# A change to a kernel

A Trainium2 kernel in Tile. Each change is traced through the code before it is run; then its result is given, and at the end why.

## The inputs

From the reference program:

~~~python
D_MODEL = 1024
BATCH = 1
SEQ = 1024
DEPTH = 1
CHUNK = 64
LEFT_CHUNKS = 8
BAND_CHUNKS = LEFT_CHUNKS + 1
BAND = BAND_CHUNKS * CHUNK
N_HEADS = 8
HEAD_DIM = 64
ATTN_WIDTH = N_HEADS * HEAD_DIM
MAX_REL = 128
N_REL = CHUNK + MAX_REL
ATTN_SCALE = 1.0 / math.sqrt(HEAD_DIM)
NEG_INF = -1e30
SSM_WIDTH = 512
SSM_GROUP = 16
SSM_GROUPS = SSM_WIDTH // SSM_GROUP
SSM_STATE = 64
DT_MIN = 0.001
DT_MAX = 0.1
NORM_EPS = 1e-6
IN_COLS = 4 * ATTN_WIDTH + 2 * SSM_WIDTH + 2 * D_MODEL
SPLITS = list(np.cumsum([ATTN_WIDTH, ATTN_WIDTH, ATTN_WIDTH, ATTN_WIDTH, SSM_WIDTH, SSM_WIDTH, D_MODEL])[:])
kernel_name = "hybrid_band_attn_s5_gated_block"
~~~

The reference program's inputs, by name, type and shape:

~~~text
x: float32 [1, 1024, 1024]
norm_gain: float32 [1, 1024]
w_in: float32 [1, 1024, 5120]
rel_bias: float32 [1, 8, 192]
ssm_a_re: float32 [1, 32, 64]
ssm_a_im: float32 [1, 32, 64]
ssm_log_dt: float32 [1, 32]
ssm_b_re: float32 [1, 32, 64, 16]
ssm_b_im: float32 [1, 32, 64, 16]
ssm_c_re: float32 [1, 32, 16, 64]
ssm_c_im: float32 [1, 32, 16, 64]
ssm_d: float32 [1, 512]
w_glu: float32 [1, 512, 1024]
b_glu: float32 [1, 1024]
w_attn_out: float32 [1, 512, 1024]
w_ssm_out: float32 [1, 512, 1024]
gate_bias: float32 [1, 2048]
w_out: float32 [1, 1024, 1024]
final_gain: float32 [1024]
~~~

## The kernel

This version passes the check below.

~~~python
import math
from contextlib import ExitStack
import concourse.bass as bass
import concourse.tile as tile
from concourse import mybir
from concourse._compat import with_exitstack
from concourse.masks import make_identity
F32 = mybir.dt.float32
F32R = mybir.dt.float32r
I32 = mybir.dt.int32
AF = mybir.ActivationFunctionType
ALU = mybir.AluOpType
PSUM = bass.MemoryType.PSUM
DRAM = bass.MemoryType.DRAM
P = 128
L = 1024
D = 1024
KT = D // P
HALF = 512
NH = 8
DH = 64
GC = 16
NS = 64
T8 = 8
NJ = L // T8
NP = 16
MAGIC = 12582912.0
RATE_SSM = 4.0
RATE_ATT = 1.0
ATT_ENG = [None, {mybir.EngineType.PE}, {mybir.EngineType.PE, mybir.EngineType.DVE}, {mybir.EngineType.PE, mybir.EngineType.DVE, mybir.EngineType.Activation}, {mybir.EngineType.PE, mybir.EngineType.Activation}]
FINE = 1
ATTM = 1
YP = 1
LAG = 2
STM = 1
SSMM = 0
SSM_STEPS = [10, 4, 4, 0, 2, 28, 22, 4]
XTB = 5
NU = 4
MV = 6
PLO = 1
PL = 1
PL0 = 1
NEWT = 1
NWARM = 20
HPV = 1
PATTERN = "STSTT"
VB = 8
NHOLD = 1
NPM = 3
NPB = 6
NGA = 5
WVP = 0
@with_exitstack
def trunk_kernel(ctx: ExitStack, tc: tile.TileContext, x, x_t, ng, w_m, w_v, bias, a_re, a_im, log_dt,
                 b_re, b_im, c_re, c_im, d_gc, w_glu, b_glu, w_ao, w_so, gate_b, w_out, fg, out):
    nc = tc.nc
    vec, act, pool, pe = nc.vector, nc.scalar, nc.gpsimd, nc.tensor
    const = ctx.enter_context(tc.tile_pool(name="const", bufs=1))
    h16 = ctx.enter_context(tc.tile_pool(name="h16", bufs=4))
    wp = ctx.enter_context(tc.tile_pool(name="wp", bufs=2))
    vp = ctx.enter_context(tc.tile_pool(name="vp", bufs=8))
    zp = ctx.enter_context(tc.tile_pool(name="zp", bufs=4))
    dr = ctx.enter_context(tc.tile_pool(name="dr", bufs=1, space=DRAM))
    ps_m = ctx.enter_context(tc.tile_pool(name="ps_m", bufs=NPM, space=PSUM))
    ps_2 = ctx.enter_context(tc.tile_pool(name="ps_2", bufs=5 - NPM, space=PSUM))
    ps_t = ctx.enter_context(tc.tile_pool(name="ps_t", bufs=2, space=PSUM))
    ps_v = ctx.enter_context(tc.tile_pool(name="ps_v", bufs=1, space=PSUM))
    def pm():
        return ps_m.tile([P, HALF], F32, tag="mm", name="mm")
    def pt():
        return ps_t.tile([P, HALF], F32, tag="pt", name="pt")
    ident = const.tile([P, P], F32, name="ident")
    make_identity(nc, ident)
    ones = const.tile([P, P], F32, name="ones")
    vec.memset(ones, 1.0)
    ng_c = const.tile([P, KT], F32, name="ng_c")
    wps = pt()
    for n in range(NWARM):
        pe.transpose(wps[:, :P], ident, ident)
    warm = const.tile([P, 1], F32, name="warm")
    vec.memset(warm, 0.0)
    act.activation(out=warm, in_=warm, func=AF.Sqrt)
    def tt(o, a, b, op, eng=None):
        (eng or vec).tensor_tensor(out=o, in0=a, in1=b, op=op)
    def ts(o, a, s1, op0, s2=None, op1=None, eng=None):
        if op1 is None:
            (eng or vec).tensor_scalar(out=o, in0=a, scalar1=s1, scalar2=None, op0=op0)
        else:
            (eng or vec).tensor_scalar(out=o, in0=a, scalar1=s1, scalar2=s2, op0=op0, op1=op1)
    def stt(o, a, s, b, op0, op1):
        vec.scalar_tensor_tensor(out=o, in0=a, scalar=s, in1=b, op0=op0, op1=op1)
    MUL, ADD, SUB = ALU.mult, ALU.add, ALU.subtract
    def split_hi(hi, src):
        act.activation(out=hi, in_=src, func=AF.Copy)
    def split_lo(lo, src, hi, eng=None):
        (eng or vec).tensor_tensor(out=lo, in0=src, in1=hi.bitcast(F32), op=SUB)
    def mm3(ps, lh, ll, rh, rl, first, last):
        pe.matmul(ps, lh, rh, start=first, stop=False)
        pe.matmul(ps, lh, rl, start=False, stop=False)
        pe.matmul(ps, ll, rh, start=False, stop=last)
    def rsqrt_mean(pool_, ss, n, eps, out=None):
        w = ss.shape[1]
        v = pool_.tile([P, 4], F32, tag="rs_v", name="rs_v")[:, :w]
        r = pool_.tile([P, 4], F32, tag="rs_r", name="rs_r")[:, :w]
        u = pool_.tile([P, 4], F32, tag="rs_u", name="rs_u")[:, :w]
        ts(v, ss, 1.0 / n, MUL, eps, ADD)
        vec.reciprocal(out=u, in_=v)
        act.activation(out=r, in_=u, func=AF.Sqrt)
        for _ in range(NEWT):
            if w == 1:
                stt(u, r, v, r, MUL, MUL)
            else:
                tt(u, r, r, MUL)
                tt(u, u, v, MUL)
            ts(u, u, -0.5, MUL, 1.5, ADD)
            o, r = r, r if out is None else out
            tt(r, o, u, MUL)
        return r
    def w_dma(src):
        def go():
            raw = wp.tile([P, D], F32, tag="w_raw", name="w_raw", bufs=1)
            nc.sync.dma_start(out=raw, in_=src)
            return raw
        return go
    def w_split(raw):
        hi = wp.tile([P, D], F32R, tag="w_hi", name="w_hi")
        lo = wp.tile([P, D], F32R, tag="w_lo", name="w_lo")
        split_hi(hi, raw)
        split_lo(lo, raw, hi)
        return hi.rearrange("p (k m) -> p k m", m=P), lo.rearrange("p (k m) -> p k m", m=P)
    class Stream:
        def __init__(self):
            self.w = None
            self.raw = None
        def start(self, task):
            self.w = task[1](task[0]())
        def run(self, tasks, after=None):
            for n, (_, _, run, ny) in enumerate(tasks):
                nxt = tasks[n + 1] if n + 1 < len(tasks) else after
                w, raw = self.w, None
                if nxt is not None:
                    with tc.high_priority():
                        raw = nxt[0]()
                for i, _ in enumerate(run(w)):
                    if i == max(ny // 2 - 1, 0) and nxt is not None:
                        with tc.high_priority():
                            self.w = nxt[1](raw)
                    yield
    stream = Stream()
    hT = []
    def proj(w, half):
        wh, wl = w
        ps = pm()
        sl = slice(half * HALF, (half + 1) * HALF)
        for k in range(KT):
            q, r = divmod(k, 4)
            mm3(ps, wh[:, k, :], wl[:, k, :], hT[0][q][:, r, sl], hT[1][q][:, r, sl], k == 0, k == KT - 1)
            if k % FINE == FINE - 1 and k < KT - 1:
                yield None
        yield ps
    def proj_task(src, evac):
        def run(w):
            for half in range(2):
                for ps in proj(w, half):
                    if ps is not None:
                        evac(half, ps)
                    yield
        return (w_dma(src), w_split, run, 2 * KT // FINE)
    def drive(main, back, rate):
        acc = 0.0
        for _ in main:
            acc += rate() if callable(rate) else rate
            while acc >= 1.0:
                next(back, None)
                acc -= 1.0
    sp = {}
    def ssm_params(tp, cpool):
        n2 = [P, NP]
        def ct(name, shape=n2):
            return cpool.tile(list(shape), F32, name=name)
        cnt = [0]
        blk = []
        def tmp(shape=n2, dt=F32):
            n = 1
            for z in shape[1:]:
                n *= z
            if not blk or cnt[0] + n > D:
                blk.append(tp.tile([P, D], F32, tag=("uu", "m", "el", "hs")[len(blk)], name="prm"))
                cnt[0] = 0
            v = blk[-1][:, cnt[0]:cnt[0] + n]
            cnt[0] += n
            if len(shape) == 3:
                v = v.rearrange("p (a b) -> p a b", a=shape[1])
            return v if dt == F32 else v.bitcast(dt)
        def exp_(o, xin):
            xc, k, r, p_, k1 = tmp(), tmp(), tmp(), tmp(), tmp()
            e1, e2 = tmp(n2, I32), tmp(n2, I32)
            ts(xc, xin, 173.0, ALU.min, -173.0, ALU.max)
            ts(k, xc, 1.4426950408889634, MUL, MAGIC, ADD)
            ts(k, k, -MAGIC, ADD)
            stt(r, k, -0.693359375, xc, MUL, ADD)
            stt(r, k, 2.12194440e-4, r, MUL, ADD)
            ts(p_, r, 1.0 / 5040.0, MUL)
            for c in (1.0 / 720, 1.0 / 120, 1.0 / 24, 1.0 / 6, 0.5, 1.0):
                stt(p_, p_, c, r, ADD, MUL)
            ts(k1, k, 0.5, MUL, MAGIC, ADD)
            ts(k1, k1, -MAGIC, ADD)
            tt(k, k, k1, SUB)
            ts(k1, k1, 127.0, ADD)
            ts(e1, k1, 8388608.0, MUL)
            ts(k, k, 127.0, ADD)
            ts(e2, k, 8388608.0, MUL)
            stt(o, p_, 1.0, e1.bitcast(F32), ADD, MUL)
            tt(o, o, e2.bitcast(F32), MUL)
        def cmul(orr, oi, ar, ai, br, bi, shape):
            t1, t2 = tmp(shape), tmp(shape)
            tt(t1, ar, br, MUL)
            tt(t2, ai, bi, MUL)
            tt(orr, t1, t2, SUB)
            t3, t4 = tmp(shape), tmp(shape)
            tt(t3, ar, bi, MUL)
            tt(t4, ai, br, MUL)
            tt(oi, t3, t4, ADD)
        lre, lim, ldt = tmp(), tmp(), tmp()
        bre, bim = tmp([P, NP, GC]), tmp([P, NP, GC])
        cre, cim = ct("c_re", [P, NP, GC]), ct("c_im", [P, NP, GC])
        for o, s in ((lre, a_re), (lim, a_im), (ldt, log_dt), (bre, b_re), (bim, b_im), (cre, c_re), (cim, c_im)):
            nc.scalar.dma_start(out=o, in_=s)
        dt, xr, mag, th = tmp(), tmp(), tmp(), tmp()
        exp_(dt, ldt)
        tt(xr, lre, dt, MUL)
        exp_(mag, xr)
        tt(th, lim, dt, MUL)
        k, r, r2, s, c = tmp(), tmp(), tmp(), tmp(), tmp()
        ts(k, th, 0.6366197723675814, MUL, MAGIC, ADD)
        ts(k, k, -MAGIC, ADD)
        stt(r, k, -1.5703125, th, MUL, ADD)
        stt(r, k, -4.8375129699707031e-4, r, MUL, ADD)
        stt(r, k, -7.5495243072509766e-8, r, MUL, ADD)
        stt(r, k, -2.5631600e-12, r, MUL, ADD)
        tt(r2, r, r, MUL)
        ts(s, r2, 2.7557319e-6, MUL)
        for cc in (-1.9841270e-4, 8.3333333e-3, -1.6666667e-1):
            stt(s, s, cc, r2, ADD, MUL)
        stt(s, s, 1.0, r, ADD, MUL)
        ts(c, r2, -2.7557319e-7, MUL)
        for cc in (2.4801587e-5, -1.3888889e-3, 4.1666667e-2, -0.5):
            stt(c, c, cc, r2, ADD, MUL)
        ts(c, c, 1.0, ADD)
        q, b2, sw, nsw, sg = tmp(), tmp(), tmp(), tmp(), tmp()
        ts(q, k, 0.25, MUL, -0.375, ADD)
        ts(q, q, MAGIC, ADD)
        ts(q, q, -MAGIC, ADD)
        stt(q, q, -4.0, k, MUL, ADD)
        ts(b2, q, 2.0, ALU.is_ge)
        stt(sw, b2, -2.0, q, MUL, ADD)
        ts(nsw, sw, -1.0, MUL, 1.0, ADD)
        cs, sn, t1, t2 = tmp(), tmp(), tmp(), tmp()
        tt(t1, s, nsw, MUL)
        tt(t2, c, sw, MUL)
        tt(sn, t1, t2, ADD)
        t3, t4 = tmp(), tmp()
        tt(t3, c, nsw, MUL)
        tt(t4, s, sw, MUL)
        tt(cs, t3, t4, ADD)
        ts(sg, b2, -2.0, MUL, 1.0, ADD)
        tt(sn, sn, sg, MUL)
        tt(sg, sw, b2, SUB)
        tt(sg, sg, sg, MUL)
        ts(sg, sg, -2.0, MUL, 1.0, ADD)
        tt(cs, cs, sg, MUL)
        pwr, pwi = ct("pwr", [P, 9, NP]), ct("pwi", [P, 9, NP])
        vec.memset(pwr[:, 0, :], 1.0)
        vec.memset(pwi[:, 0, :], 0.0)
        tt(pwr[:, 1, :], mag, cs, MUL)
        tt(pwi[:, 1, :], mag, sn, MUL)
        for n in (1, 2, 4):
            sh = [P, n, NP]
            cmul(pwr[:, n + 1:2 * n + 1, :], pwi[:, n + 1:2 * n + 1, :], pwr[:, 1:n + 1, :], pwi[:, 1:n + 1, :],
                 pwr[:, n:n + 1, :].broadcast_to(sh), pwi[:, n:n + 1, :].broadcast_to(sh), sh)
        nr, den, fr, fi = tmp(), tmp(), tmp(), tmp()
        ts(nr, pwr[:, 1, :], -1.0, ADD)
        ni = pwi[:, 1, :]
        tt(t1, lre, lre, MUL)
        tt(t2, lim, lim, MUL)
        tt(den, t1, t2, ADD)
        vec.reciprocal(out=den, in_=den)
        tt(t1, nr, lre, MUL)
        tt(t2, ni, lim, MUL)
        tt(fr, t1, t2, ADD)
        tt(fr, fr, den, MUL)
        tt(t3, ni, lre, MUL)
        tt(t4, nr, lim, MUL)
        tt(fi, t3, t4, SUB)
        tt(fi, fi, den, MUL)
        bbr, bbi = ct("bbr", [P, NP, GC]), ct("bbi", [P, NP, GC])
        sh = [P, NP, GC]
        cmul(bbr, bbi, fr.unsqueeze(2).broadcast_to(sh), fi.unsqueeze(2).broadcast_to(sh), bre, bim, sh)
        m8 = ct("m8")
        tt(m8, mag, mag, MUL)
        tt(m8, m8, m8, MUL)
        tt(m8, m8, m8, MUL)
        mur, mui = ct("mur", [P, 7, NP]), ct("mui", [P, 7, NP])
        def sqr(orr, oi, ar, ai):
            u1, u2, u3 = tmp(), tmp(), tmp()
            tt(u1, ar, ar, MUL)
            tt(u2, ai, ai, MUL)
            stt(u3, ar, 2.0, ai, MUL, MUL)
            g = tmp()
            tt(g, u1, u2, ADD)
            ts(g, g, -1.0, MUL, 2.0, ADD)
            tt(u1, u1, u2, SUB)
            tt(orr, u1, g, MUL)
            tt(oi, u3, g, MUL)
        x1, y1, x2, y2 = tmp(), tmp(), tmp(), tmp()
        sqr(x1, y1, cs, sn)
        sqr(x2, y2, x1, y1)
        sqr(mur[:, 0, :], mui[:, 0, :], x2, y2)
        for n in range(1, 7):
            sqr(mur[:, n, :], mui[:, n, :], mur[:, n - 1, :], mui[:, n - 1, :])
        dsb = ct("dsb", [GC, 2 * NP])
        nc.scalar.dma_start(out=dsb, in_=d_gc)
        ddg = ct("ddg", [GC, 2 * NP, GC])
        sh = [GC, 2 * NP, GC]
        tt(ddg, ident[:GC, :GC].unsqueeze(1).broadcast_to(sh), dsb.unsqueeze(2).broadcast_to(sh), MUL)
        sp.update(cre=cre, cim=cim, pwr=pwr, pwi=pwi, bbr=bbr, bbi=bbi, m8=m8, mur=mur, mui=mui, ddg=ddg)
    u_dr = [dr.tile([T8, P, NJ], F32, name=f"u_dr{b}") for b in range(4)]
    y_dr = [dr.tile([T8, P, NJ], F32, name=f"y_dr{b}") for b in range(4)]
    k_dr = [dr.tile([GC, 8, 2 * T8 - 1, GC], F32, name=f"k_dr{b}") for b in range(4)]
    def steps(n):
        for _ in range(SSM_STEPS[n]):
            yield
    def ssm_batch(b, sb, u_ready):
        pr = slice(4 * b, 4 * b + 4)
        v4 = "p a (t c) -> p a t c"
        def tmp(shape, i):
            z = sb.tile([P, 4 * 9 * GC], F32, tag=f"tmp{i}", name=f"tmp{i}")
            n = 1
            for s in shape[1:]:
                n *= s
            v = z[:, :n]
            if len(shape) == 4:
                return v.rearrange("p (a b c) -> p a b c", a=shape[1], b=shape[2])
            return v.rearrange("p (a b) -> p a b", a=shape[1])
        def cmul(orr, oi, ar, ai, br, bi, shape, conj=False):
            t1, t2 = tmp(shape, 0), tmp(shape, 1)
            tt(t1, ar, br, MUL)
            tt(t2, ai, bi, MUL)
            tt(orr, t1, t2, ADD if conj else SUB)
            t3, t4 = tmp(shape, 0), tmp(shape, 1)
            tt(t3, ai, br, MUL)
            tt(t4, ar, bi, MUL)
            tt(oi, t3, t4, SUB if conj else ADD)
        sh = [P, 4, T8, GC]
        er = sb.tile([P, 4, T8 * GC], F32, tag="er", name="er")
        ei = sb.tile([P, 4, T8 * GC], F32, tag="ei", name="ei")
        lam = [sp[n][:, 0:T8, pr].rearrange("p t g -> p g t").unsqueeze(3).broadcast_to(sh) for n in ("pwr", "pwi")]
        bb = [sp[n][:, pr, :].unsqueeze(2).broadcast_to(sh) for n in ("bbr", "bbi")]
        cmul(er.rearrange(v4, c=GC), ei.rearrange(v4, c=GC), lam[0], lam[1], bb[0], bb[1], sh)
        sh = [P, 4, 9, GC]
        qr = sb.tile([P, 4, 9 * GC], F32, tag="rr", name="qr")
        qi = sb.tile([P, 4, 9 * GC], F32, tag="ri", name="qi")
        lam = [sp[n][:, :, pr].rearrange("p t g -> p g t").unsqueeze(3).broadcast_to(sh) for n in ("pwr", "pwi")]
        cc = [sp[n][:, pr, :].unsqueeze(2).broadcast_to(sh) for n in ("cre", "cim")]
        cmul(qr.rearrange(v4, c=GC), qi.rearrange(v4, c=GC), lam[0], lam[1], cc[0], cc[1], sh)
        yield from steps(0)
        el = sb.tile([P, 4, 2, 2, NS], F32, tag="el", name="el")
        for hp in range(2):
            tp = pt().rearrange("p (a g r s) -> p a g r s", a=2, g=2, r=2)
            for a in range(2):
                for ri_, e in enumerate((er, ei)):
                    pe.transpose(tp[:, a, :, ri_, :], e[:, 2 * hp + a, :], ident)
            act.copy(out=el[:, 2 * hp:2 * hp + 2], in_=tp)
        qs = sb.tile([P, 4, 2, 9 * GC], F32, tag="qs", name="qs")
        bs = sb.tile([P, 4, 2, GC], F32, tag="bs", name="bs")
        for g in range(2):
            src = slice(64 * g, 64 * g + 64)
            act.copy(out=qs[0:64, :, g, :], in_=qr[src])
            act.mul(out=qs[64:128, :, g, :], in_=qi[src], mul=-1.0)
            act.copy(out=bs[0:64, :, g, :], in_=sp["bbr"][src, pr, :])
            act.copy(out=bs[64:128, :, g, :], in_=sp["bbi"][src, pr, :])
        yield from steps(2)
        kt = sb.tile([GC, 8, T8, GC], F32, tag="hs", name="kt")
        for hp in range(2):
            kp = pt()
            for i in range(4):
                a, g = 2 * hp + i // 2, i % 2
                pe.matmul(kp[:GC, i * P:(i + 1) * P], bs[:, a, g, :], qs[:, a, g, 0:P], start=True, stop=True)
            act.copy(out=kt[:, 4 * hp:4 * hp + 4].rearrange("c g t k -> c (g t k)"), in_=kp[:GC])
        tt(kt[:, :, 0, :], kt[:, :, 0, :], sp["ddg"][:, 8 * b:8 * b + 8, :], ADD)
        m = sb.tile([P, 8, T8, GC], F32, tag="m", name="m")
        nc.gpsimd.dma_start(out=k_dr[b][:, :, T8 - 1:, :], in_=kt)
        for r in range(T8):
            nc.gpsimd.dma_start(out=m[r * GC:(r + 1) * GC], in_=k_dr[b][:, :, r:r + T8, :])
        yield from steps(7)
        while not u_ready():
            yield
        uu = sb.tile([P, 8, NJ], F32, tag="uu", name="uu")
        nc.sync.dma_start(out=uu, in_=u_dr[b].rearrange("s (c g) j -> (s c) g j", g=8))
        tr = sb.tile([P, 4, NJ], F32, tag="tr", name="tr")
        ti = sb.tile([P, 4, NJ], F32, tag="ti", name="ti")
        vec.memset(tr[:, :, 0:1], 1.0)
        vec.memset(ti[:, :, 0:1], 0.0)
        for lv in range(7):
            n = 1 << lv
            sh = [P, 4, n]
            cmul(tr[:, :, n:2 * n], ti[:, :, n:2 * n], tr[:, :, 0:n], ti[:, :, 0:n],
                 sp["mur"][:, lv, pr].unsqueeze(2).broadcast_to(sh), sp["mui"][:, lv, pr].unsqueeze(2).broadcast_to(sh), sh)
        yield from steps(1)
        pe2 = [ps_2.tile([P, 4, NJ], F32, tag="s", name="b2") for _ in range(2)]
        for g in range(2):
            for a in range(4):
                pe.matmul(pe2[g][:, a, :], el[:, a, g].rearrange("p r s -> p (r s)"), uu[:, 2 * a + g, :],
                          start=True, stop=True)
        er = sb.tile([P, 4, NJ], F32, tag="er", name="sr")
        ei = sb.tile([P, 4, NJ], F32, tag="ei", name="si")
        for g in range(2):
            d = slice(64 * g, 64 * g + 64)
            act.copy(out=er[d], in_=pe2[g][0:64])
            act.copy(out=ei[d], in_=pe2[g][64:128])
        rr = sb.tile([P, 4, NJ], F32, tag="rr", name="rr")
        ri = sb.tile([P, 4, NJ], F32, tag="ri", name="ri")
        vec.memset(rr[:, :, 0:1], 0.0)
        vec.memset(ri[:, :, 0:1], 0.0)
        n = NJ - 1
        cmul(rr[:, :, 1:], ri[:, :, 1:], er[:, :, :n], ei[:, :, :n], tr[:, :, 1:], ti[:, :, 1:], [P, 4, n], conj=True)
        fr = sb.tile([P, 4, NJ], F32, tag="er", name="fr")
        fi = sb.tile([P, 4, NJ], F32, tag="ei", name="fi")
        for a in range(4):
            m8 = sp["m8"][:, 4 * b + a:4 * b + a + 1].broadcast_to([P, NJ])
            for o, i_ in ((fr, rr), (fi, ri)):
                vec.tensor_tensor_scan(out=o[:, a, :], data0=m8, data1=i_[:, a, :], initial=0.0, op0=MUL, op1=ADD)
        cmul(rr, ri, fr, fi, tr, ti, [P, 4, NJ])
        yield from steps(6)
        hs = sb.tile([P, 4, 2, NJ], F32, tag="hs", name="hs")
        for g in range(2):
            src = slice(64 * g, 64 * g + 64)
            act.copy(out=hs[0:64, :, g, :], in_=rr[src])
            act.copy(out=hs[64:128, :, g, :], in_=ri[src])
        yield from steps(3)
        yt = sb.tile([P, 8, NJ], F32, tag="yt", name="yt")
        for hp in range(2):
            py = pt()
            for i in range(4):
                a, g = 2 * hp + i // 2, i % 2
                o = py[:, i * P:(i + 1) * P]
                pe.matmul(o, m[:, 2 * a + g].rearrange("p t c -> p (t c)"), uu[:, 2 * a + g, :], start=True, stop=False)
                pe.matmul(o, qs[:, a, g, GC:], hs[:, a, g, :], start=False, stop=True)
            act.activation(out=yt[:, 4 * hp:4 * hp + 4, :].rearrange("p g j -> p (g j)"), in_=py, func=AF.Gelu_apprx_tanh)
        nc.sync.dma_start(out=y_dr[b].rearrange("t (c g) j -> (t c) g j", g=8), in_=yt)
        yield from steps(4)
    V, za = [], [None] * 4
    sb_cm = tc.tile_pool(name="ssm", bufs=1, side="right")
    sb = sb_cm.__enter__()
    xp_cm = tc.tile_pool(name="xp", bufs=1, side="right")
    xp = xp_cm.__enter__()
    xt = {}
    def load_x(i):
        a = vp.tile([P, D], F32, tag="v", name="x")
        nc.sync.dma_start(out=a, in_=x[i * P:(i + 1) * P, :])
        xt[i] = a
    xts = {}
    def load_xt(i, whole=True):
        xts[i] = vp.tile([P, KT, P], F32, tag="v", name="xt") if i == 5 else xp.tile([P, KT, P], F32, tag="xt", name="xt", bufs=XTB)
        if whole:
            nc.sync.dma_start(out=xts[i], in_=x_t[i])
    def load_xt_half(i, q):
        nc.sync.dma_start(out=xts[i][:, 4 * q:4 * q + 4, :], in_=x_t[i][:, 4 * q:4 * q + 4, :])
    wv, wv_h, wv_l = [], [], []
    def load_wv(i):
        raw = vp.tile([P, 2, HALF], F32, tag="v", name="wv_raw")
        nc.sync.dma_start(out=raw, in_=w_v[:, 2 * i:2 * i + 2, :])
        wv.append(raw)
    def new_wv(i):
        p_, t = (wp, ("w_hi", "w_lo")) if i < 2 else (zp, ("z", "z"))
        wv_h.append(p_.tile([P, 2, HALF], F32R, tag=t[0], name="wv_hi"))
        wv_l.append(p_.tile([P, 2, HALF], F32R, tag=t[1], name="wv_lo"))
    def hi_wv(i, j=slice(0, 2)):
        split_hi(wv_h[i][:, j, :], wv[i][:, j, :])
    def lo_wv(i, j=slice(0, 2), eng=None):
        split_lo(wv_l[i][:, j, :], wv[i][:, j, :], wv_h[i][:, j, :], eng)
    for j in range(2):
        hT.append([h16.tile([P, 4, L], F32R, tag="h16", name=f"hT{j}{q}") for q in range(2)])
    last_norm, last_sq = [None], [None]
    groups = {}
    def squares(tiles):
        g = groups[tiles] = xp.tile([P, 4], F32, tag="ss", name="ss", bufs=2)
        for j, i in enumerate(tiles):
            a = xt.pop(i)
            last_sq[0] = act.activation(out=a, in_=a, func=AF.Square, accum_out=g[:, j:j + 1])
    def root(tiles):
        n = len(tiles)
        inv = xp.tile([P, 4], F32, tag="inv" + str(tiles[0]), name="inv")[:, :n]
        rsqrt_mean(xp, groups[tiles][:, :n], D, 1e-6, inv)
        dg = xp.tile([P, 3, P], F32, tag="dg", name="dg")
        for j, i in enumerate(tiles):
            invs[i] = inv[:, j:j + 1]
            ts(dg[:, j, :], ident, inv[:, j:j + 1], MUL)
        groups[tiles] = dg
    bcs = {}
    def bcast(tiles):
        n = len(tiles)
        bc = pt()
        pe.matmul(bc[:, :n * P], ones, groups[tiles][:, :n, :].rearrange("p a b -> p (a b)"), start=True, stop=True)
        for j, i in enumerate(tiles):
            bcs[i] = bc[:, j * P:(j + 1) * P]
    def gain(i, q, eng=None):
        xg = xts[i][:, 4 * q:4 * q + 4, :]
        tt(xg, xg, ng_c[:, 4 * q:4 * q + 4].unsqueeze(2).broadcast_to([P, 4, P]), MUL, eng or pool)
    def half_x(i, q):
        return xts[i][:, 4 * q:4 * q + 4, :]
    def scale(i, q, bc):
        xg = half_x(i, q)
        last_norm[0] = vec.tensor_tensor(out=xg, in0=xg, in1=bc.unsqueeze(1).broadcast_to([P, 4, P]), op=MUL)
    def hi_h(i, q):
        split_hi(hT[0][q][:, :, i * P:(i + 1) * P], half_x(i, q))
    def lo_h(i, q, eng=None):
        sl = slice(i * P, (i + 1) * P)
        split_lo(hT[1][q][:, :, sl], half_x(i, q), hT[0][q][:, :, sl], eng)
    invs = [None] * KT
    def gains(i):
        gain(i, 0)
        gain(i, 1)
    def norm(i, eng=None):
        scale(i, 0, bcs[i])
        scale(i, 1, bcs[i])
        hi_h(i, 0)
        hi_h(i, 1)
        lo_h(i, 0, eng)
        lo_h(i, 1, eng)
    def v_prod(ps, i, k):
        sl = slice(i * P, (i + 1) * P)
        q, r = divmod(k, 4)
        mm3(ps, hT[0][q][:, r, sl], hT[1][q][:, r, sl], wv_h[k // 2][:, k % 2, :], wv_l[k // 2][:, k % 2, :],
            k == 0, k == KT - 1)
    def v_evac(ps, i):
        vt = vp.tile([P, NH, 2, DH], F32R, tag="v", name="vt")
        pv = ps.rearrange("p (h d) -> p h d", h=NH)
        if i < NU:
            act.activation(out=vt[:, :, 0, :], in_=pv, func=AF.Copy, scale=invs[i])
            stt(vt[:, :, 1, :], pv, invs[i], vt[:, :, 0, :].bitcast(F32), MUL, SUB)
        else:
            split_hi(vt[:, :, 0, :], pv)
            split_lo(vt[:, :, 1, :], pv, vt[:, :, 0, :])
        V.append(vt)
    def v_tile(i):
        ps = pm()
        for k in range(KT):
            v_prod(ps, i, k)
            yield
        v_evac(ps, i)
        yield
    def z_task(dst, i, src):
        def evac(half, ps):
            if half == 0:
                dst[i] = zp.tile([P, L], F32, tag="z", name="z")
            act.activation(out=dst[i][:, half * HALF:(half + 1) * HALF], in_=ps, func=AF.Silu)
        return proj_task(src, evac)
    u_done = [False] * 4
    def u_task(b):
        box = {}
        def evac(half, ps):
            if half == 0:
                box["us"] = sb.tile([P, T8, NJ], F32, tag="yt", name="us")
            us = box["us"]
            act.copy(out=us[:, :, half * 64:half * 64 + 64],
                     in_=ps.rearrange("c (j s) -> c s j", s=T8)[:, ::-1, :])
            if half == 1:
                nc.sync.dma_start(out=u_dr[b].rearrange("s p j -> p s j"), in_=us)
                u_done[b] = True
        return proj_task(w_m[b], evac)
    def ssm_all():
        yield from steps(5)
        zero = sb.tile([GC, 8, T8 - 1, GC], F32, tag="hs", name="zero")
        pool.memset(zero, 0.0)
        with tc.issue_after(last_sq[0].ins):
            for b in range(4):
                nc.scalar.dma_start(out=k_dr[b][:, :, 0:T8 - 1, :], in_=zero)
        for b in range(4):
            yield from ssm_batch(b, sb, lambda: u_done[b])
    qk_pools = [None, None]
    pairs = {}
    qk_done = set()
    def qk_tasks(p):
        hs = pairs[p] = [{}, {}]
        def evac_q(half, ps):
            if half == 0:
                bp = qk_pools[p % 2]
                ql = bp.tile([P, L], F32R, tag="blk", name="ql")
                for e in range(2):
                    hs[e]["ql"] = ql
                    hs[e]["qq"] = bp.tile([P, L], F32R, tag="blk", name="qq")
                    hs[e]["k2"] = bp.tile([P, L], F32R, tag="blk", name="k2")
            sl = slice(half * HALF, (half + 1) * HALF)
            for e in range(2):
                own, oth = slice(64 * e, 64 * e + 64), slice(64 - 64 * e, 128 - 64 * e)
                qq, ql = hs[e]["qq"], hs[e]["ql"]
                act.activation(out=qq[own, sl], in_=ps[own], func=AF.Copy, scale=0.125)
                act.activation(out=qq[oth, sl], in_=ps[own], func=AF.Copy, scale=0.125)
                stt(ql[own, sl], ps[own], 0.125, qq[own, sl].bitcast(F32), MUL, SUB)
        def evac_k(half, ps):
            sl = slice(half * HALF, (half + 1) * HALF)
            for e in range(2):
                own, oth = slice(64 * e, 64 * e + 64), slice(64 - 64 * e, 128 - 64 * e)
                k2 = hs[e]["k2"]
                act.activation(out=k2[own, sl], in_=ps[own], func=AF.Copy)
                tt(k2[oth, sl], ps[own], k2[own, sl].bitcast(F32), SUB)
            if half == 1:
                qk_done.add(p)
        return [proj_task(w_m[8 + 2 * p], evac_q), proj_task(w_m[9 + 2 * p], evac_k)]
    nc.scalar.dma_start(out=ng_c, in_=ng)
    u_tasks = [u_task(b) for b in range(4)]
    back = None
    ET = mybir.EngineType
    load_xt(0, False)
    load_xt(1, False)
    load_xt_half(0, 0)
    load_wv(0)
    load_xt_half(1, 0)
    load_wv(1)
    load_xt_half(0, 1)
    load_xt_half(1, 1)
    load_wv(2)
    load_wv(3)
    load_xt(2)
    load_x(0)
    load_x(1)
    load_xt(3)
    load_x(4)
    load_xt(4)
    load_x(2)
    load_x(3)
    load_x(5)
    load_xt(5)
    load_x(6)
    for i in range(4):
        new_wv(i)
    with tc.manual_schedule(engines={ET.PE, ET.DVE, ET.Activation, ET.Pool}) if STM else ExitStack():
        def head(i, q, eng=None):
            if eng != 0:
                gain(i, q, eng)
            hi_h(i, q)
            lo_h(i, q)
        gain(0, 0, vec)
        hi_h(0, 0)
        lo_h(0, 0)
        hi_wv(0, slice(0, 1))
        lo_wv(0, slice(0, 1))
        hi_wv(0, slice(1, 2))
        lo_wv(0, slice(1, 2))
        head(1, 0)
        pss = [pm(), pm()]
        for k in (0, 1):
            v_prod(pss[0], 0, k)
        for k in (0, 1):
            v_prod(pss[1], 1, k)
        hi_wv(1)
        lo_wv(1)
        for i in range(2):
            for k in (2, 3):
                v_prod(pss[i], i, k)
        head(0, 1)
        head(1, 1)
        for j in (2, 3):
            hi_wv(j)
            lo_wv(j)
            for i in range(2):
                for k in (2 * j, 2 * j + 1):
                    v_prod(pss[i], i, k)
    vps = pss + [None] * 6
    slow = pool if PLO else None
    todo = {
        (2, 0): lambda: (head(2, 0), head(2, 1)),
        (2, 1): lambda: (squares((0, 1)), root((0, 1)), gains(3), v_evac(vps[0], 0), v_evac(vps[1], 1), load_x(7), load_xt(6), load_xt(7)),
        (2, 6): lambda: (head(3, 0, 0), head(3, 1, 0)),
        (3, 0): lambda: (bcast((0, 1)), gains(4), squares((4,)), root((4,))),
        (3, 3): lambda: (bcast((4,)), norm(4), squares((2, 3, 5)), norm(0, slow), root((2, 3, 5))),
        (4, 4): lambda: (bcast((2, 3, 5)), gains(5), v_evac(vps[2], 2), norm(5), v_evac(vps[3], 3), norm(1, slow)),
        (5, 0): lambda: (squares((6, 7)), root((6, 7)), v_evac(vps[4], 4)),
        (5, 4): lambda: (bcast((6, 7)), gains(6), norm(6), norm(2, slow), gains(7)),
        (6, 0): lambda: (norm(7), v_evac(vps[5], 5), norm(3, slow)),
    }
    def products(i):
        for k in range(KT):
            f = todo.pop((i, k), None)
            if f:
                f()
            if k == 0:
                vps[i] = pm()
            v_prod(vps[i], i, k)
    with tc.manual_schedule(engines={ET.PE}) if STM else ExitStack():
        for i in range(2, MV):
            products(i)
    for i in range(MV, KT):
        if i == KT - 1:
            first_raw = u_tasks[0][0]()
            stream.w = u_tasks[0][1](first_raw)
        products(i)
    for i in range(6, KT):
        v_evac(vps[i], i)
    for f in todo.values():
        f()
    xp_cm.__exit__(None, None, None)
    with tc.issue_after(last_norm[0].ins), tc.issue_after(last_sq[0].ins):
        ssm_params(sb, sb)
    back = ssm_all()
    z_tasks = [z_task(za, m, w_m[4 + m]) for m in range(4)]
    qk0_cm = tc.tile_pool(name="blk0", bufs=5)
    qk_pools[0] = qk0_cm.__enter__()
    zs_dr = [dr.tile([P, L], F32, name=f"zs_dr{m}") for m in range(4)]
    def zs_task(m):
        box = {}
        def evac(half, ps):
            if half == 0:
                box["z"] = qk_pools[0].tile([P, L], F32, tag="blk", name="zst")
            z = box["z"]
            act.activation(out=z[:, half * HALF:(half + 1) * HALF], in_=ps, func=AF.Silu)
            if half == 1:
                nc.sync.dma_start(out=zs_dr[m], in_=z)
        return proj_task(w_m[16 + m], evac)
    tasks = u_tasks + z_tasks + [zs_task(m) for m in range(4)] + qk_tasks(0)
    nxt = qk_tasks(1)
    with tc.manual_schedule(engines=ATT_ENG[SSMM]) if SSMM else ExitStack():
        drive(stream.run(tasks, nxt[0]), back, RATE_SSM * FINE / 4)
        for _ in back:
            pass
    sb_cm.__exit__(None, None, None)
    qk1_cm = tc.tile_pool(name="blk1", reuse_waits="tile", bufs=5)
    qk_pools[1] = qk1_cm.__enter__()
    at_cm = tc.tile_pool(name="at", reuse_waits="tile", bufs=2)
    at = at_cm.__enter__()
    def load_bias(h):
        bt = at.tile([P, 640], F32, tag="bias", name="bias")
        nc.sync.dma_start(out=bt, in_=bias[h])
        pool.memset(bt[0:64, 576:640], -1e30)
        pool.memset(bt[64:128, 0:64], -1e30)
        return bt
    def scores(h, i, bt, probs):
        hd = pairs[h // 2][h % 2]
        e = h % 2
        own = slice(64 * e, 64 * e + 64)
        nk = min(i, 4) + 1
        w, k0 = nk * P, (i - nk + 1) * P
        qsl = slice(i * P, (i + 1) * P)
        nb, cw = (2, w // 2) if nk == 5 else (1, w)
        pr = at.tile([P, 640], F32, tag="p", name="p", bufs=NPB)
        mx = at.tile([P, 2], F32, tag="mx", name="mx", bufs=4)
        sm = at.tile([P, 1], F32, tag="sm", name="sm", bufs=4)
        for c in range(nb):
            ps = ps_2.tile([P, HALF], F32, tag="s", name="s")[:, :cw]
            ksl = slice(k0 + c * cw, k0 + (c + 1) * cw)
            pe.matmul(ps, hd["qq"][:, qsl], hd["k2"][:, ksl], start=True, stop=False)
            pe.matmul(ps, hd["ql"][own, qsl], hd["k2"][own, ksl], start=False, stop=True)
            vec.tensor_tensor_reduce(out=pr[:, c * cw:(c + 1) * cw], in0=ps,
                                     in1=bt[:, 640 - w + c * cw:640 - w + (c + 1) * cw],
                                     scale=1.0, scalar=-3.0e38, op0=ADD, op1=ALU.max, accum_out=mx[:, c:c + 1])
        if nb == 2:
            ts(mx[:, 0:1], mx[:, 0:1], mx[:, 1:2], ALU.max, -1.0, MUL)
        else:
            ts(mx[:, 0:1], mx[:, 0:1], -1.0, MUL)
        act.activation(out=pr[:, :w], in_=pr[:, :w], func=AF.Exp, bias=mx[:, 0:1], accum_out=sm)
        vec.reciprocal(out=sm, in_=sm)
        pool.tensor_scalar(out=pr[:, :w], in0=pr[:, :w], scalar1=sm, scalar2=1.0, op0=MUL, op1=MUL)
        probs[h, i] = pr
    last_turn, last_act = [None], [None]
    class Values:
        def __init__(self):
            self.turned = []
        def turn(self, h, i, blocks, first, last):
            if first:
                self.po = ps_v.tile([P, HALF], F32, tag="pv", name="pv")
            tp = pt()
            n = 0
            for kt_, qs_ in blocks:
                for q in qs_:
                    k = kt_ - max(q - 4, 0)
                    last_turn[0] = pe.transpose(tp[:, n:n + P], probs[h, q][:, k * P:(k + 1) * P], ident).ins
                    n += P
            th = at.tile([P, HALF], F32R, tag="th", name="th", bufs=PL + 1)
            tl = at.tile([P, HALF], F32R, tag="tl", name="tl", bufs=PL + 1)
            with tc.high_priority(HPV):
                split_hi(th[:, :n], tp[:, :n])
                split_lo(tl[:, :n], tp[:, :n], th[:, :n])
            self.turned.append((h, i, blocks, self.po, first, last, th, tl))
        def prod(self):
            h, i, blocks, po, first, last, th, tl = self.turned.pop(0)
            c0 = 0
            for n, (kt_, qs_) in enumerate(blocks):
                w = len(qs_) * P
                o = po[:, (qs_[0] % 4) * P:(qs_[0] % 4) * P + w]
                lhs = V[kt_][:, h].rearrange("p r d -> p (r d)")
                cs = slice(c0, c0 + w)
                c0 += w
                pe.matmul(o, lhs, th[:, cs], start=first and n == 0, stop=False)
                pe.matmul(o, lhs, tl[:, cs], start=False, stop=last and n == len(blocks) - 1)
            if last:
                own = slice(64 * (h % 2), 64 * (h % 2) + 64)
                z = za[h // 2]
                sl = slice((i // 4) * HALF, (i // 4 + 1) * HALF)
                y = at.tile([P, HALF], F32, tag="y", name="y", bufs=1)
                last_act[0] = act.copy(out=y[own], in_=po[64:128]).ins
                tt(y[own], po[0:64], y[own], ADD)
                tt(z[own, sl], z[own, sl], y[own], MUL, pool if YP else vec)
    gb = const.tile([P, 2 * KT], F32, name="gb")
    nc.scalar.dma_start(out=gb, in_=gate_b)
    bg = const.tile([P, KT], F32, name="bg")
    nc.scalar.dma_start(out=bg, in_=b_glu)
    mg = [None] * KT
    def ga_task(m, bp):
        def evac(half, ps):
            if half == 0:
                mg[m] = bp().tile([P, L], F32, tag="blk", name="mg")
            o = mg[m][:, half * HALF:(half + 1) * HALF]
            act.activation(out=o, in_=ps, func=AF.Identity, bias=gb[:, m:m + 1])
        return proj_task(w_m[20 + m], evac)
    ga = [ga_task(m, lambda: qk_pools[0]) for m in range(5)] + [ga_task(m, lambda: qk_pools[1]) for m in range(5, KT)]
    probs = {}
    bts = {}
    def turns(i):
        if i == 0:
            return [[(0, [0, 1]), (1, [1])]]
        if i == 2:
            return [[(0, [2, 3]), (1, [2, 3])], [(2, [2, 3]), (3, [3])]]
        return [[(i - 3, [i, i + 1]), (i - 2, [i, i + 1])], [(i - 1, [i, i + 1]), (i, [i, i + 1])],
                [(i - 4, [i]), (i + 1, [i + 1])]]
    def attention():
        vals = Values()
        def score(u):
            for q in range(2):
                h, i = u // 4, 2 * (u % 4) + q
                if h not in bts:
                    bts[h] = load_bias(h)
                scores(h, i, bts[h], probs)
                yield
        def value(u):
            h, i = u // 4, 2 * (u % 4)
            gr = turns(i)
            for n, g in enumerate(gr):
                vals.turn(h, i, g, i % 4 == 0 and n == 0, i % 4 == 2 and n == len(gr) - 1)
                yield
            for q in range(2):
                del probs[h, i + q]
        for u in range(4 * NH + LAG):
            sc = score(u) if u < 4 * NH else iter(())
            va = value(u - LAG) if u >= LAG else iter(())
            while u < 4 * NH and u // 8 not in qk_done:
                yield
            for c in PATTERN:
                if c == "S":
                    if next(sc, sc) is not sc:
                        yield
                else:
                    if next(va, va) is not va:
                        yield
                    if len(vals.turned) > PL - 1 + (c == "T" and PL0):
                        vals.prod()
                        yield
            for _ in va:
                assert False
            for _ in sc:
                assert False
        while vals.turned:
            vals.prod()
            yield
    att = attention()
    tasks = nxt
    man = tc.manual_schedule(engines=ATT_ENG[ATTM]) if ATTM else ExitStack()
    with man:
        for p in range(4):
            nxt = qk_tasks(p + 2) if p < 2 else ga[:NGA] if p < 3 else ga[NGA:NGA + 1] + [None]
            units = 52 + (-14 if p == 0 else 14 if p == 3 else 0) * LAG / 2
            drive(stream.run(tasks, nxt[0]), att, RATE_ATT * units / (len(tasks) * 2 * KT / FINE))
            tasks = nxt
        for _ in att:
            pass
    at_cm.__exit__(None, None, None)
    rest_cm = tc.tile_pool(name="rest", reuse_waits="tile", bufs=2)
    rest = rest_cm.__enter__()
    def split_y(raws):
        hs, ls = [], []
        for r in raws:
            hi = vp.tile([P, L], F32R, tag="v", name="y_hi")
            lo = vp.tile([P, L], F32R, tag="v", name="y_lo")
            split_hi(hi, r)
            split_lo(lo, r, hi)
            hs.append(hi)
            ls.append(lo)
        return hs, ls
    def o_dma(src):
        def go():
            raw = rest.tile([P, HALF], F32, tag="o_raw", name="o_raw")
            nc.sync.dma_start(out=raw, in_=src)
            return raw
        return go
    def o_split(raw):
        hi = rest.tile([P, HALF], F32R, tag="o_hi", name="o_hi")
        lo = rest.tile([P, HALF], F32R, tag="o_lo", name="o_lo")
        split_hi(hi, raw)
        split_lo(lo, raw, hi)
        return hi.rearrange("p (k m) -> p k m", m=P), lo.rearrange("p (k m) -> p k m", m=P)
    def o_task(src, y, evac):
        def run(w):
            yh, yl = y
            for half in range(2):
                ps = pm()
                sl = slice(half * HALF, (half + 1) * HALF)
                for k in range(4):
                    mm3(ps, w[0][:, k, :], w[1][:, k, :], yh[k][:, sl], yl[k][:, sl], k == 0, k == 3)
                evac(half, ps)
                yield
        return (o_dma(src), o_split, run, 2)
    def a_task(m, y):
        def evac(half, ps):
            sl = slice(half * HALF, (half + 1) * HALF)
            with tc.issue_after(last_act[0]):
                act.activation(out=mg[m][:, sl], in_=mg[m][:, sl], func=AF.Sigmoid)
            tt(mg[m][:, sl], ps, mg[m][:, sl], MUL)
        return o_task(w_ao[m], y, evac)
    def gs_tasks(m, y):
        sgs = {}
        def evac_g(half, ps):
            sgs[half] = rest.tile([P, HALF], F32, tag="sg", name="sg", bufs=6)
            act.activation(out=sgs[half], in_=ps, func=AF.Sigmoid, bias=gb[:, KT + m:KT + m + 1])
        def evac(half, ps):
            sl = slice(half * HALF, (half + 1) * HALF)
            tt(sgs[half], ps, sgs[half], MUL)
            tt(mg[m][:, sl], mg[m][:, sl], sgs[half], ADD)
        return [proj_task(w_m[28 + m], evac_g), o_task(w_so[m], y, evac)]
    ya, ys = [[], []], [[], []]
    zs = [None] * 4
    yg = [[], []]
    def glu_tasks(m):
        sgs = {}
        def evac_b(half, ps):
            sgs[half] = rest.tile([P, HALF], F32, tag="sg", name="sg", bufs=6)
            act.activation(out=sgs[half], in_=ps, func=AF.Sigmoid, bias=bg[:, 4 + m:5 + m])
        def evac_a(half, ps):
            sl = slice(half * HALF, (half + 1) * HALF)
            if half == 0:
                zs[m] = zp.tile([P, L], F32, tag="z", name="zs")
                nc.sync.dma_start(out=zs[m], in_=zs_dr[m])
            stt(sgs[half], ps, bg[:, m:m + 1], sgs[half], ADD, MUL)
            tt(zs[m][:, sl], zs[m][:, sl], sgs[half], MUL)
        return [o_task(w_glu[4 + m], yg, evac_b), o_task(w_glu[m], yg, evac_a)]
    gs = [gs_tasks(m, ys) for m in range(KT)]
    glu = [t for m in range(4) for t in glu_tasks(m)]
    seq = ga[NGA:] + [a_task(m, ya) for m in range(KT)] + [gs[0][0]]
    tail = [gs[1][0]]
    for m in range(KT):
        tail.append(gs[m][1])
        if m + 2 < KT:
            tail.append(gs[m + 2][0])
    hs, ls = split_y(za)
    ya[0].extend(hs)
    ya[1].extend(ls)
    gen = stream.run(seq, glu[0])
    for _ in range(4 * KT // FINE):
        if NHOLD:
            with tc.issue_after(last_turn[0]):
                next(gen)
        else:
            next(gen)
    for _ in gen:
        pass
    for b in range(4):
        yr = rest.tile([P, T8, NJ], F32, tag="yr", name="yr")
        nc.sync.dma_start(out=yr, in_=y_dr[b].rearrange("t p j -> p t j"))
        src = yr.rearrange("c t j -> c j t")
        hi = vp.tile([P, L], F32R, tag="v", name="g_hi")
        lo = vp.tile([P, L], F32R, tag="v", name="g_lo")
        v3 = "c (j t) -> c j t"
        split_hi(hi.rearrange(v3, t=T8), src)
        split_lo(lo.rearrange(v3, t=T8), src, hi.rearrange(v3, t=T8))
        yg[0].append(hi)
        yg[1].append(lo)
    for _ in stream.run(glu, tail[0]):
        pass
    hs, ls = split_y(zs)
    ys[0].extend(hs)
    ys[1].extend(ls)
    wo_h, wo_l = [None] * KT, [None] * KT
    big = []
    def load_wo(k):
        raw = rest.tile([P, D], F32, tag="yr", name="wo_raw")
        nc.sync.dma_start(out=raw, in_=w_out[k * P:(k + 1) * P, :])
        if k < 2:
            hi, lo = (zp.tile([P, D], F32R, tag="z", name="wo_z") for _ in range(2))
        elif k < 3:
            hi, lo = (qk_pools[1].tile([P, D], F32R, tag="blk", name="wo_b") for _ in range(2))
        else:
            if not big:
                big.extend(h16.tile([P, 4, D], F32R, tag="h16", name="wo_h") for _ in range(4))
            j = k - 3
            hi, lo = big[j // 4][:, j % 4, :], big[2 + j // 4][:, j % 4, :]
        split_hi(hi, raw)
        split_lo(lo, raw, hi)
        wo_h[k], wo_l[k] = hi, lo
    for n, _ in enumerate(stream.run(tail)):
        if n in (20, 26, 32):
            load_wo((n - 20) // 6)
        if n == 4 * 7 + 2 * 6 - 1:
            for k in range(3, KT):
                load_wo(k)
    rest_cm.__exit__(None, None, None)
    with tc.tile_pool(name="fin", reuse_waits="tile", bufs=2) as fin:
        fg_b = fin.tile([P, D], F32, name="fg_b", bufs=1)
        nc.scalar.dma_start(out=fg_b, in_=fg.partition_broadcast(P))
        for i in range(KT):
            sl = slice(i * P, (i + 1) * P)
            xi = fin.tile([P, D], F32, tag="x", name="x")
            nc.sync.dma_start(out=xi, in_=x[sl, :])
            mh = wp.tile([P, KT, P], F32R, tag="w_hi", name="mh")
            ml = wp.tile([P, KT, P], F32R, tag="w_lo", name="ml")
            for k in range(KT):
                split_hi(mh[:, k, :], mg[k][:, sl])
                split_lo(ml[:, k, :], mg[k][:, sl], mh[:, k, :])
            o = fin.tile([P, D], F32, tag="o", name="o")
            ss = fin.tile([P, 2], F32, tag="ss", name="ss")
            def add_x(n, ps):
                cs = slice(n * HALF, (n + 1) * HALF)
                tt(xi[:, cs], ps, xi[:, cs], ADD)
                act.activation(out=o[:, cs], in_=xi[:, cs], func=AF.Square, accum_out=ss[:, n:n + 1])
            pss = [pm(), pm()]
            if i == 0:
                for k in range(KT):
                    for n in range(2):
                        cs = slice(n * HALF, (n + 1) * HALF)
                        mm3(pss[n], mh[:, k, :], ml[:, k, :], wo_h[k][:, cs], wo_l[k][:, cs], k == 0, k == KT - 1)
                for n in range(2):
                    add_x(n, pss[n])
            else:
                for n in range(2):
                    cs = slice(n * HALF, (n + 1) * HALF)
                    for k in range(KT):
                        mm3(pss[n], mh[:, k, :], ml[:, k, :], wo_h[k][:, cs], wo_l[k][:, cs], k == 0, k == KT - 1)
                    add_x(n, pss[n])
            tt(ss[:, 0:1], ss[:, 0:1], ss[:, 1:2], ADD)
            inv = rsqrt_mean(fin, ss[:, 0:1], D, 1e-6)
            for n in range(2):
                cs = slice(n * HALF, (n + 1) * HALF)
                stt(o[:, cs], xi[:, cs], inv, fg_b[:, cs], MUL, MUL)
                (nc.sync, nc.scalar)[n].dma_start(out=out[sl, cs], in_=o[:, cs])
    qk1_cm.__exit__(None, None, None)
    qk0_cm.__exit__(None, None, None)
_INS = ["x", "x_t", "ng", "w_m", "w_v", "bias", "a_re", "a_im", "log_dt", "b_re", "b_im", "c_re", "c_im", "d_gc",
        "w_glu", "b_glu", "w_ao", "w_so", "gate_b", "w_out", "fg"]
def _layout(inp):
    import numpy as np
    g = {k: np.asarray(v) for k, v in inp.items()}
    w_in = g["w_in"][0]
    mt = lambda w: np.ascontiguousarray(
        w.reshape(w.shape[0] // P, P, w.shape[1] // P, P).transpose(2, 1, 0, 3).reshape(w.shape[1] // P, P, -1))
    wt = mt(w_in)
    perm = np.arange(P).reshape(8, GC).T.ravel()
    wt[16:20] = wt.reshape(40, P, KT, P)[16:20][..., perm].reshape(4, P, D)
    glu = g["w_glu"][0].reshape(4, P, -1)[:, perm].reshape(HALF, -1)
    order = ([16, 17, 18, 19] + [12, 13, 14, 15] + [0, 4, 1, 5, 2, 6, 3, 7] + [20, 21, 22, 23]
             + list(range(24, 40)))
    idx = np.clip(512 + np.arange(P)[:, None] - np.arange(640)[None, :], -63, 128) + 63
    st = lambda a: np.ascontiguousarray(
        a.reshape(NP, 2, NS, -1).transpose(1, 2, 0, 3).reshape(P, NP, -1))
    ldt = np.broadcast_to(g["ssm_log_dt"][0][:, None], (2 * NP, NS))
    colsp = lambda v: np.ascontiguousarray(v.reshape(-1, P).T)
    return {
        "x": np.ascontiguousarray(g["x"][0]),
        "x_t": np.ascontiguousarray(g["x"][0].reshape(KT, P, KT, P).transpose(0, 3, 2, 1)),
        "ng": colsp(g["norm_gain"][0]),
        "w_m": np.ascontiguousarray(wt[order]),
        "w_v": np.ascontiguousarray(w_in[:, 1024:1536].reshape(KT, P, HALF).transpose(1, 0, 2)),
        "bias": np.ascontiguousarray(g["rel_bias"][0][:, idx]),
        "a_re": st(g["ssm_a_re"][0])[:, :, 0].copy(),
        "a_im": st(g["ssm_a_im"][0])[:, :, 0].copy(),
        "log_dt": st(ldt)[:, :, 0].copy(),
        "b_re": st(g["ssm_b_re"][0]),
        "b_im": st(g["ssm_b_im"][0]),
        "c_re": st(g["ssm_c_re"][0].transpose(0, 2, 1)),
        "c_im": st(g["ssm_c_im"][0].transpose(0, 2, 1)),
        "d_gc": np.ascontiguousarray(g["ssm_d"][0].reshape(2 * NP, GC).T),
        "w_glu": mt(glu),
        "b_glu": colsp(g["b_glu"][0]),
        "w_ao": mt(g["w_attn_out"][0]),
        "w_so": mt(g["w_ssm_out"][0]),
        "gate_b": colsp(g["gate_bias"][0]),
        "w_out": g["w_out"][0],
        "fg": g["final_gain"],
    }
def kernel(**inputs):
    import concourse.bacc as _bacc
    import concourse.tile as _tile
    from concourse import mybir as _mybir
    from concourse.bass_utils import run_bass_kernel_spmd as _run
    lay = _layout(inputs)
    nc = _bacc.Bacc("TRN2", target_bir_lowering=False, num_devices=1)
    arrays, args = {}, []
    for name in _INS:
        a = lay[name]
        arrays[f"in_{name}_dram"] = a
        args.append(nc.dram_tensor(f"in_{name}_dram", a.shape, _mybir.dt.from_np(a.dtype), kind="ExternalInput").ap())
    args.append(nc.dram_tensor("out_0_dram", (L, D), F32, kind="ExternalOutput").ap())
    with _tile.TileContext(nc, schedule_with_timeline_sim=True) as tc:
        trunk_kernel(tc, *args)
    r = _run(nc, [arrays], core_ids=[0])
    return r.results[0]["out_0_dram"].reshape(1, L, D)
~~~

## The check

Each version is built for the chip and then run in the instruction-level simulator with its race detector on. The run must end, and the outputs must be finite and agree with the reference within bounds. A version can fail by a data race, a semaphore race, a deadlock, NaN or inf, wrong values, a read of memory that it has not written, or a refusal by the build. The simulator fills memory that was never written with NaN and refuses most reads of bytes that still belong to an earlier tile. Tile gives a tile its slot at its first write; tiles of one tag take their slots in the order in which the code first writes them, while other ready work may be reordered; a deadlock over slots is found when the kernel is built.

## Change 1, to the kernel above

~~~diff
--- before.py
+++ after.py
@@ -462,7 +462,8 @@
         xt[i] = a
     xts = {}
     def load_xt(i, whole=True):
-        xts[i] = vp.tile([P, KT, P], F32, tag="v", name="xt") if i == 5 else xp.tile([P, KT, P], F32, tag="xt", name="xt", bufs=XTB)
+        p_, t, n = (vp, "v", None) if i == 5 else (sb, ("hs", "el")[i - 6], None) if i > 5 else (xp, "xt", XTB)
+        xts[i] = p_.tile([P, KT, P], F32, tag=t, name="xt", bufs=n)
         if whole:
             nc.sync.dma_start(out=xts[i], in_=x_t[i])
     def load_xt_half(i, q):
@@ -493,16 +494,16 @@
         n = len(tiles)
         inv = xp.tile([P, 4], F32, tag="inv" + str(tiles[0]), name="inv")[:, :n]
         rsqrt_mean(xp, groups[tiles][:, :n], D, 1e-6, inv)
-        dg = xp.tile([P, 3, P], F32, tag="dg", name="dg")
         for j, i in enumerate(tiles):
             invs[i] = inv[:, j:j + 1]
-            ts(dg[:, j, :], ident, inv[:, j:j + 1], MUL)
-        groups[tiles] = dg
     bcs = {}
     def bcast(tiles):
         n = len(tiles)
         bc = pt()
-        pe.matmul(bc[:, :n * P], ones, groups[tiles][:, :n, :].rearrange("p a b -> p (a b)"), start=True, stop=True)
+        dg = xp.tile([P, 2, P], F32, tag="dg", name="dg", bufs=2)
+        for j, i in enumerate(tiles):
+            ts(dg[:, j, :], ident, invs[i], MUL)
+        pe.matmul(bc[:, :n * P], ones, dg[:, :n, :].rearrange("p a b -> p (a b)"), start=True, stop=True)
         for j, i in enumerate(tiles):
             bcs[i] = bc[:, j * P:(j + 1) * P]
     def gain(i, q, eng=None):
@@ -629,10 +630,10 @@
     load_xt(3)
     load_x(4)
     load_xt(4)
+    load_x(5)
+    load_xt(5)
     load_x(2)
     load_x(3)
-    load_x(5)
-    load_xt(5)
     load_x(6)
     for i in range(4):
         new_wv(i)
@@ -674,12 +675,12 @@
         (2, 0): lambda: (head(2, 0), head(2, 1)),
         (2, 1): lambda: (squares((0, 1)), root((0, 1)), gains(3), v_evac(vps[0], 0), v_evac(vps[1], 1), load_x(7), load_xt(6), load_xt(7)),
         (2, 6): lambda: (head(3, 0, 0), head(3, 1, 0)),
-        (3, 0): lambda: (bcast((0, 1)), gains(4), squares((4,)), root((4,))),
-        (3, 3): lambda: (bcast((4,)), norm(4), squares((2, 3, 5)), norm(0, slow), root((2, 3, 5))),
-        (4, 4): lambda: (bcast((2, 3, 5)), gains(5), v_evac(vps[2], 2), norm(5), v_evac(vps[3], 3), norm(1, slow)),
-        (5, 0): lambda: (squares((6, 7)), root((6, 7)), v_evac(vps[4], 4)),
-        (5, 4): lambda: (bcast((6, 7)), gains(6), norm(6), norm(2, slow), gains(7)),
-        (6, 0): lambda: (norm(7), v_evac(vps[5], 5), norm(3, slow)),
+        (3, 0): lambda: (squares((4,)), root((4,)), gains(4)),
+        (3, 3): lambda: (bcast((4,)), norm(4), squares((5,)), root((5,)), gains(5), squares((2, 3)), root((2, 3))),
+        (4, 2): lambda: (bcast((5,)), norm(5), v_evac(vps[2], 2), v_evac(vps[3], 3), squares((6, 7)), root((6, 7)), gains(6), gains(7)),
+        (5, 2): lambda: (bcast((6, 7)), norm(6), norm(7), v_evac(vps[4], 4)),
+        (5, 5): lambda: (bcast((0, 1)), norm(0, slow), norm(1, slow)),
+        (6, 0): lambda: (bcast((2, 3)), norm(2, slow), norm(3, slow), v_evac(vps[5], 5)),
     }
     def products(i):
         for k in range(KT):
~~~

### Trace

1. The diff, in order.
   - `load_xt`: xt6 and xt7 move from `xp` tag `xt` to `sb` tags `hs` and `el`. xt5 stays in `vp` tag `v`.
   - `root`: no longer builds `dg`.
   - `bcast`: builds `dg` as `[P, 2, P]` with two slots, from `invs`.
   - Loads: x5 and xt5 now precede x2 and x3.
   - `todo`: squares, roots, broadcasts, gains, norms and evacuations are regrouped. Keys are (2,0), (2,1), (2,6), (3,0), (3,3), (4,2), (5,2), (5,5), (6,0).

2. Are the new names bound, and do the shapes fit? `sb = sb_cm.__enter__()` stands above `load_xt`. The tuple `("hs", "el")[i - 6]` is indexed only under `i > 5`, giving `hs` for 6 and `el` for 7. `xt` is 8*128*4 = 4096 bytes. `hs` already holds 4*2*128*4 = 4096 and `el` 4*2*2*64*4 = 4096, so neither slot grows. `bufs=n` is None for `vp` and `sb`; the printed lines do not show how `tile()` treats None, though falling back to the pool's count is the natural reading.

3. Does SBUF still fit before `xp` closes? In bytes per partition:
   - const: ident 512, ones 512, ng_c, warm and bg 32 each, gb 64, together 1184.
   - h16 65536, wp 20480, vp 32768, zp 16384. With const: 136352.
   - sb parameters: 2048 (c) + 1152 (pwr, pwi) + 2048 (bb) + 64 + 896 + 128 + 2048 = 8384.
   - sb batch tags: 4608 + 4096 + 4608 + 4096 + 4608 + 512 + 4096*5 (hs, m, uu, tr with ti, yt) = 43008. sb is 51392.
   - xp: xt 20480, ss 64, rs 96, five inv tags 160, dg 2048, together 22848.

   The sum is 210592. The Trainium skill's SBUF page gives about 208 KiB usable. That leaves about 2200; the old version had about 2800. The growth is 544 bytes and fits. Later, with `blk0` and no `xp`, the sum is 208224, unchanged.

4. Can the eight `v` slots cycle? First writes in code order are wv0, wv1, wv2, wv3, x0, x1, x4, x5, filling all eight. Then xt5, x2, x3, x6 take the four `wv` slots, freed by `lo_wv` in the first manual block. That block needs only xt0, xt1, the `wv` loads and ng_c, all issued earlier, so the sync queue is not waiting on itself. vt0 and vt1 follow `squares((0, 1))`, which frees x0 and x1. x7 takes x4's slot after `squares((4,))` at (3,0); x4 was loaded far ahead. vt2 takes x5's, freed by `squares((5,))` at (3,3).

5. The remaining frees are x2 and x3 at (3,3), xt5 after `norm(5)` at (4,2), x6 and x7 after `squares((6, 7))` at (4,2). These are five slots for vt3 to vt7, written at (4,2), (5,2), (6,0) and after the loop. Neither freeing instruction comes after the tile that needs it. The count ends at eight live V tiles in eight slots.

6. Does the sync queue block on xt6 or xt7? They follow x7. x7 waits only for ACT's square of x4. `hs` and `el` are untouched then: their next tenants are the `prm` blocks of `ssm_params` and then `zero`, `kt` and `el`. Those come after `norm(6)` and `norm(7)` in code, so slot release covers the last `lo_h` reads. `issue_after` places the parameter work behind norm(3)'s last scale and the last square. Neither of these waits for parameter work, so no ring forms.

7. Is every x tile and gain present? `squares` pops 0, 1 at (2,1); 4 at (3,0); 5, then 2, 3 at (3,3); 6, 7 at (4,2), where `load_x(7)` has run. Gains: 0 in `gain(0, 0, vec)` and `head`, 1 and 2 in `head`, 3 at (2,1), 4 at (3,0), 5 at (3,3), 6 and 7 at (4,2). Each happens once, before its norm. `head(3, 0, 0)` skips the gain as before.

8. Does v_prod read the intended h? Tiles 0 to 3 use unnormalised h and `v_evac` scales by `invs`. norm(0) and norm(1) are at (5,5), norm(2) and norm(3) at (6,0), after their products. Tile 4 is normalised at (3,3) before (4,0), tile 5 at (4,2) before (5,0), tiles 6 and 7 at (5,2) before (6,0) and (7,0). v_evac(2) and v_evac(3) at (4,2) need invs[2] and [3], made at (3,3). Values hold.

9. PSUM tag `mm`, three slots, PE order fixed to tile 5. vps[2] takes the third. vps[3] at (3,0) needs v_evac(0) of (2,1), vps[4] needs v_evac(1). vps[5] at (5,0) needs v_evac(2) of (4,2), which needs x2, x3 and root((2,3)) but no later PE work. vps[6] needs v_evac(3), vps[7] needs v_evac(4) at (5,2). Products of tile 4 are finished there. No cycle.

10. PSUM tag `pt`, two slots: wps, bc4, bc5, bc67, bc01, bc23. bc5 reuses wps. bc67 needs norm(4)'s scales, bc01 norm(5)'s, bc23 those of norm(6) and norm(7). Each is coded before the next broadcast. bc67 in the fixed PE order needs x7 and the (6,7) root, which rest on step 6's chain only.

11. `dg`: could a third tile overwrite one still read? Five tiles share two slots; the third waits for the first matmul. Written columns `j < n` equal the read `:n`, with n at most 2, so no NaN enters. `invs` for 0 to 3 are kept until (5,5) and (6,0), and each inv has its own tag: inv0, inv4, inv5, inv2, inv6. `ss` has two slots, each read by the root directly after.

12. Order of `V`: 0, 1, 2, 3, 4, 5, then 6, 7. All `todo` keys are popped at i from 2 to 6. `pool` receives only SBUF operands in `gains` and `lo_h`.

13. The riskiest new access is xt6 and xt7 in `hs` and `el`, closed by the later first write of the parameter blocks in those tags. The slot chain of `v` closes through `squares((4,))` and `squares((5,))`. Remaining doubt lies in the about 2200 spare bytes and `bufs=None`. The forecast is a pass.

Verdict before the run: it passes the check (chance of passing: 86 in 100).

### Result

The version passed the check.

## Why change 1 passed

A near version deadlocked:

~~~text
DeadlockException: Deadlock detected!
Tile tr_1484 (needed by I-1486, InstMemset from kernel.py::403) is waiting for a slot of tag 'tr' (without tag= or offset=, a tile's tag is its name) of pool 'ssm' (bufs=1); all of that tag's slots are held by tr_1087.
Tile ti_1485 (needed by I-1487, InstMemset from kernel.py::404) is waiting for a slot of tag 'ti' (without tag= or offset=, a tile's tag is its name) of pool 'ssm' (bufs=1); all of that tag's slots are held by ti_1088.
[cut]
~~~

From that version to this one:

~~~diff
--- before.py
+++ after.py
@@ -495,14 +495,14 @@
         inv = xp.tile([P, 4], F32, tag="inv" + str(tiles[0]), name="inv")[:, :n]
         rsqrt_mean(xp, groups[tiles][:, :n], D, 1e-6, inv)
-        dg = xp.tile([P, 3, P], F32, tag="dg", name="dg")
         for j, i in enumerate(tiles):
             invs[i] = inv[:, j:j + 1]
-            ts(dg[:, j, :], ident, inv[:, j:j + 1], MUL)
-        groups[tiles] = dg
     bcs = {}
     def bcast(tiles):
         n = len(tiles)
         bc = pt()
-        pe.matmul(bc[:, :n * P], ones, groups[tiles][:, :n, :].rearrange("p a b -> p (a b)"), start=True, stop=True)
+        dg = xp.tile([P, 2, P], F32, tag="dg", name="dg", bufs=2)
+        for j, i in enumerate(tiles):
+            ts(dg[:, j, :], ident, invs[i], MUL)
+        pe.matmul(bc[:, :n * P], ones, dg[:, :n, :].rearrange("p a b -> p (a b)"), start=True, stop=True)
         for j, i in enumerate(tiles):
             bcs[i] = bc[:, j * P:(j + 1) * P]
~~~

The tight place is the life of `dg` against the fixed PE order. The regrouped `todo` calls `root((0, 1))` at (2, 1), but `bcast((0, 1))` only at (5, 5), after the broadcasts of (4,), (5,) and (6, 7).

In the near version `root` wrote `dg`, in a tag with one slot (`xp` has `bufs=1`). The tile of (0, 1) kept that slot until its matmul at (5, 5). The tile of (4,), first written at (3, 0), had to wait for it, while `bcast((4,))` at (3, 3) stands ahead of (5, 5) under `tc.manual_schedule(engines={ET.PE})`. That is a ring.

Here `bcast` allocates `dg`, fills it from `invs` and reads it at once. The tiles are first written in the order in which PE consumes them: (4,), (5,), (6, 7), (0, 1), (2, 3). Each slot is freed by an earlier PE matmul. What waits until (5, 5) is `invs`, in its own tag `"inv" + str(tiles[0])`.

The printed message names `tr_1484` and `ti_1485` held up by `tr_1087` and `ti_1088`, not `dg`. Those are likely later SSM tiles stalled behind the stopped PE stream; the rest is cut. The differing lines touch only `dg`. The deciding rule, a slot at first write in code order, is the checker's and the code's.

On a chip. No chip run of this version is shown, and a pass in the simulator leaves that open.

The trace in hindsight. The forecast was right. Steps 9 to 11 carried it; step 11 has the deciding fact, that the third `dg` tile waits for the first matmul, but tests it only against overwriting and stale columns. It never asks what writing `dg` in `root` would have done to the PE order, so the real risk is closed only in part, and step 13 names `hs` and `el` as the riskiest access instead.

The 210592 bytes, the 544 of growth and the about 2200 spare recount the same.

Step 2 rested on a guess about `bufs=None`; the pass shows that the build accepts it and that the space fits.

To carry over. When work is regrouped so that a tile made early is read late, and one engine's order is fixed, check for each tag with few slots that its tiles are first written in the order in which that engine reads them.
